# A change to a kernel

A Trainium2 kernel in raw Bass. Each change is traced through the code before it is run; then its result is given, and at the end why.

## The inputs

From the reference program:

~~~python
D_MODEL = 1024
BATCH = 1
SEQ = 256
DEPTH = 2
N_MIXERS = 2
N_MLSTM_LAYERS = (DEPTH + N_MIXERS - 1) // N_MIXERS
N_ATTN_LAYERS = DEPTH // N_MIXERS
MLSTM_HEADS = 4
MLSTM_QK_DIM = D_MODEL // (2 * MLSTM_HEADS)
MLSTM_V_DIM = D_MODEL // MLSTM_HEADS
MLSTM_CHUNK = 128
MLSTM_N_GATES = 4 * MLSTM_HEADS
MLSTM_IN_WIDTH = 2 * MLSTM_HEADS * MLSTM_QK_DIM + 2 * D_MODEL + MLSTM_N_GATES
FGATE_BIAS_LO = 3.0
FGATE_BIAS_HI = 6.0
ATTN_HEAD_DIM = 64
ATTN_Q_HEADS = D_MODEL // ATTN_HEAD_DIM
ATTN_KV_HEADS = 4
ATTN_GROUP = ATTN_Q_HEADS // ATTN_KV_HEADS
WINDOW = 128
ATTN_BLOCK = 128
ATTN_IN_WIDTH = (ATTN_Q_HEADS + 2 * ATTN_KV_HEADS) * ATTN_HEAD_DIM
ROPE_THETA = 10000.0
D_FF = -(-(8 * D_MODEL) // (3 * 256)) * 256
EPS = 1e-6
DEPTH_2 = 1
N_META = 16
BLOCK_Q = 128
RMS_EPS = 1e-6
MLA_HEADS = 16
MLA_Q_RANK = 256
MLA_KV_RANK = 128
MLA_NOPE_DIM = 64
MLA_ROPE_DIM = 32
MLA_V_DIM = 64
MLA_WIDTH = MLA_HEADS * MLA_V_DIM
FOX_HEADS = 16
FOX_HEAD_DIM = 64
def setup_inputs(seed=0):
    out = dict(first_inputs(seed))
    for name, value in second_inputs(seed + 1).items():
        if name != "x":
            out[name + "_2"] = value
    return out
def setup_inputs(seed=0):
    import zlib
    import numpy as np
    out = dict(_drawn_inputs(seed))
    spreads = {}
    factors = {'mlstm_norm_w': 3.129, 'attn_sink': 40.634, 'norm_ffn_w': 3.12}
    for name, (base, spread) in spreads.items():
        noise = np.random.default_rng([zlib.crc32(name.encode()), seed]).standard_normal(out[name].shape)
        drawn = base * np.exp(spread * noise) if base else spread * noise
        out[name] = __import__('jax').numpy.asarray(drawn.astype(out[name].dtype))
    for name, factor in factors.items():
        out[name] = (out[name] * factor).astype(out[name].dtype)
    return out
~~~

## The kernel

This version passes the check below. Parts that the changes do not touch are left out, as marked.

~~~python
from contextlib import ExitStack
import numpy as np
import concourse.bass as bass
from concourse import mybir
from concourse.alu_op_type import AluOpType as ALU
F32 = mybir.dt.float32
F32R = mybir.dt.float32r
I32 = mybir.dt.int32
ACT = mybir.ActivationFunctionType
AX = mybir.AxisListType.X
P = 128
R = 2
S = P * R
M = 16
L = M + S
D = 1024
KT = D // P
CH = 512
# ... lines 19 to 22 left out
HD = 64
NH = 16
FB = 11
TWO_PI = 2.0 * np.pi
# ... lines 27 to 34 stand in the diff
_at = 0
for _name, _n in (("norm_mix0", 8), ("norm_mix1", 8), ("norm_ffn0", 8), ("norm_ffn1", 8), ("mlstm_norm", 8),
                  ("pre_norm", 8), ("q_norm", 2), ("kv_norm", 1), ("b_gate", 4), ("fox_b", 1), ("inv_freq", 1),
                  ("sign", 1), ("sink", 16)):
# ... lines 39 to 41 left out
L0_CONST = 2 * P + H0 * P
# ... lines 43 to 48 stand in the diff
    keys += [(n, c, r) for n in ("mv", "mo", "mout") for c in range(2) for r in range(R)]
# ... lines 50 to 53 left out
    keys += [("ffn1", f, r) for f in range(FB) for r in range(R)]
# ... lines 55 to 79 stand in the diff
        ("fk", 3): C_FK, ("fk", 7): C_FK + 1, ("fq", 3): C_FQ, ("fq", 7): C_FQ + 1}
# ... lines 81 to 91 stand in the diff
    ST[_name] = _at
# ... lines 93 to 99 stand in the diff
            return ctx.enter_context(nc.sbuf_tensor(name, shape, dt))
        def sem(name):
# ... lines 102 to 107 stand in the diff
        s_raw = sb("s_raw", [P, 2, D])
# ... lines 109 to 115 left out
        ident = sb("ident", [P, P])
# ... lines 117 to 122 left out
        def ar(off, *shape):
            n = int(np.prod(shape))
            v = arena[:, off:off + n]
            names = "abcd"[:len(shape)]
            if len(shape) == 1:
                return v
            return v.rearrange(f"p ({' '.join(names)}) -> p {' '.join(names)}", **dict(zip(names[1:], shape[1:])))
        def pcol(name, k=0, n=1):
            return par[:, PC[name] + k:PC[name] + k + n]
        y_hi = s_hi[:, :, :].rearrange("p a b -> p (a b)").rearrange("p (k t) -> p k t", k=KT)
        y_lo = s_lo[:, :, :].rearrange("p a b -> p (a b)").rearrange("p (k t) -> p k t", k=KT)
# ... lines 134 to 137 left out
        XN = ar(4224, R, D)
# ... lines 139 to 154 left out
        aqT, akT, a_v, a_mask = ar(0, 8, S), ar(2048, 2, S), ar(2560, R, S), ar(3072, R, S)
        cosT, sinT, a_o = ar(3584, S), ar(3840, S), ar(6272, R, D)
        a_sw, a_tmp, ang = ar(8320, 2, S), ar(8832, 2, S), ar(9344, 3, S)
        pos_i = ar(11648, S).bitcast(I32)
        a_sm, a_pt = ar(10112, 2, R, S), ar(11136, 4, P)
        fkT, fqT, f_v, f_vm = ar(0, 8, L), ar(2176, 8, S), s_raw[:, :, :], ar(6272, D)
        kT, v_m, v_mm = ar(7296, NH, L), ar(11648, R, D), ar(13696, D)
        o_fox, y_mix = ar(7296, R, D), ar(9344, R, D)
        q_h, sm, pt = ar(14720, 2, S), ar(15232, 2, 416), ar(16064, 640)
        b2c, b2k = ar(16704, L + S), ar(15232, L + P)
        c_mask, q_tab, k_tab, k_sum = b2c[:, 0:L], b2c[:, L:], b2k[:, 0:L], b2k[:, L:]
        cn, cqn = ar(0, 3, KC0), ar(1392, 3, 384)
# ... lines 167 to 173 stand in the diff
        w_hi_ok, w_lo_ok = sem("w_hi_ok"), sem("w_lo_ok")
        s_landed = [sem("s_landed0"), sem("s_landed1")]
        s_hi_ok, s_lo_ok, s_used = sem("s_hi_ok"), sem("s_lo_ok"), sem("s_used")
        acc_ready = [sem("acc_ready0"), sem("acc_ready1")]
        acc_free = [sem("acc_free0"), sem("acc_free1")]
        tp_ready, st_hi_ok, st_lo_ok = sem("tp_ready"), sem("st_hi_ok"), sem("st_lo_ok")
# ... lines 180 to 188 left out
        def landed(i):
            return 16 * (i + 1)
        block = ctx.enter_context(nc.Block())
        gr_ok, fa_ok, fe_ok, rows_ok, mc_ps, mc_ok = (sem(n) for n in ("gr_ok", "fa_ok", "fe_ok", "rows_ok", "mc_ps", "mc_ok"))
        kn_ps, kn_ok, bc_ps, t_ok, in_ps, ei_ok = (sem(n) for n in ("kn_ps", "kn_ok", "bc_ps", "t_ok", "in_ps", "ei_ok"))
        s0_ps, wt_ok, sd_ok, kw_ok, c_ps, c_ok, qi_ok = (sem(n) for n in ("s0_ps", "wt_ok", "sd_ok", "kw_ok", "c_ps", "c_ok", "qi_ok"))
        n_ps, rd_ok, hf_ok, n_done, hs_ok, va_ok = (sem(n) for n in ("n_ps", "rd_ok", "hf_ok", "n_done", "hs_ok", "va_ok"))
        ang_ok, tab_ok, sw_ok, rot_ok = (sem(n) for n in ("ang_ok", "tab_ok", "sw_ok", "rot_ok"))
# ... lines 197 to 206 stand in the diff
            def main_half(c, g):
                dst = w_raw[:, g, :, :].rearrange("p k n -> p (k n)")
                sp.dma_start(dst, w_main[c, g]).then_inc(w_landed[g], 16)
# ... lines 210 to 251 left out
        def _(pool):
# ... lines 253 to 259 left out
            pool.dma_start(a_mask, c_l1.rearrange("p (r s) -> p r s", r=R)).then_inc(c1_landed, 16)
            pool.dma_start(pos_i[:, :], pos_d.to_broadcast([P, S])).then_inc(pos_landed, 16)
            pool.wait_ge(h_ready, 3)
            pool.dma_start(b2c, c_b2[:, 0:L + S]).then_inc(c2_landed, 16)
# ... lines 264 to 284 stand in the diff
        def _(pe):
# ... lines 286 to 318 left out
# ... lines 319 to 331 stand in the diff
                        ins = pe.transpose(b[:, M + r * P:M + (r + 1) * P], src(r, k), ident[:, :])
                    ins.then_inc(tp_ready, 1)
            def st_wait(name, k=None):
                pe.wait_ge(st_lo_ok, ST[name] + (ST_TILES[name] if k is None else k + 1))
# ... lines 336 to 436 left out
                def turn(f):
                    for r in range(R):
                        pe.wait_ge(acc_free[(n0 + r) % 2], (n0 + r) // 2 + f + 1)
                    for ks in range(2):
                        for r in range(R):
                            ins = pe.transpose(bank[2][:, ks * S + r * P:ks * S + (r + 1) * P],
                                               ffn_nat[:, 1, r, ks * P:(ks + 1) * P], ident[:, :])
                    ins.then_inc(g_tp, 1)
# ... lines 445 to 477 left out
            def a_scores(n):
# ... lines 479 to 494 stand in the diff
                                           a_sm[:, n % 2, r, kt * P:(kt + 1) * P], ident[:, :])
# ... lines 496 to 517 stand in the diff
# ... lines 518 to 551 left out
            def mla_query(n):
                b = acc_wait(("uq", n))
                u = U_Q + n // 4
                pe.wait_ge(s_lo_ok, u + 1)
                for ks in range(2):
                    a = ks * CH + (n % 4) * P
# ... lines 558 to 572 stand in the diff
                pe.transpose(bank[5][:, 2 * P:3 * P], s_[:, 2 * M + 2 * P:416], ident[:, :])
                pe.transpose(bank[6][0:M, 0:P], s_[:, 0:M], ident[:, :])
                pe.transpose(bank[6][0:M, P:2 * P], s_[:, M + P:2 * M + P], ident[:, :]).then_inc(pt_ps, 1)
            def values(n, v, vm):
                pe.wait_ge(pt_ok, n + 1)
                pe.wait_ge(ptm_ok, n - A2 + 1)
                pe.wait_ge(o_ok, n)
                pe.matmul(bank[7][:, 0:HD], pt[0:M, 384:384 + P], vm, start=True, stop=False)
                pe.matmul(bank[7][:, 0:HD], pt[:, 0:P], v(0), start=False, stop=True)
                pe.matmul(bank[7][:, HD:2 * HD], pt[0:M, 384 + P:640], vm, start=True, stop=False)
                pe.matmul(bank[7][:, HD:2 * HD], pt[:, P:2 * P], v(0), start=False, stop=False)
                pe.matmul(bank[7][:, HD:2 * HD], pt[:, 2 * P:3 * P], v(1), start=False, stop=True).then_inc(o_ps, 1)
            def rider(key, half):
                kind = key[0]
                if kind in ("fk", "fq"):
                    b = key[1]
                    c = (C_FK if kind == "fk" else C_FQ) + b // 4
# ... lines 590 to 596 stand in the diff
                       moved=M if y else 0)
            def riders(keys, half):
                if len(keys) == 2:
# ... lines 600 to 638 stand in the diff
# ... lines 639 to 643 left out
        def _(act):
            def split_main(c, slot):
                for g in range(2):
                    act.wait_ge(w_landed[g], 16 * c + 16)
                    act.activation(w_hi[:, slot, 4 * g:4 * g + 4, :], w_raw[:, g, :, :], ACT.Copy).then_inc(w_hi_ok, 1)
            def split_side(u, after=None):
                act.wait_ge(s_landed[u % 2], 16 * (u // 2 + 1))
                if after is not None:
                    act.wait_ge(acc_ready[USE[after] % 2], USE[after] // 2 + 1)
                act.activation(s_hi[:, u % 2, :], s_raw[:, u % 2, :], ACT.Copy).then_inc(s_hi_ok, 1)
            def acc_in(key):
                n = USE[key]
                act.wait_ge(acc_ready[n % 2], n // 2 + 1)
                return acc[n % 2]
            def freed(ins, key):
                ins.then_inc(acc_free[USE[key] % 2], 1)
                if key in LAST and LAST[key] + 2 < N_CHUNKS:
                    split_main(LAST[key] + 2, LAST[key] % 2)
# ... lines 662 to 673 stand in the diff
                act.drain()
                act.activation(stat[:, 16:16 + n], stat[:, 16:16 + n], ACT.Exp, scale=-0.5).then_inc(root_ok, 1)
            def sums(name, src, after, value, meta=None):
                act.wait_ge(after, value)
# ... lines 678 to 756 left out
                def gate(f):
                    for r in range(R):
                        act.wait_ge(acc_ready[(n0 + r) % 2], (n0 + r) // 2 + f + 1)
                        act.activation(ffn_nat[:, 0, r, :], acc[(n0 + r) % 2][:, 0:256], ACT.Silu).then_inc(silu_ok, 1)
# ... lines 761 to 804 left out
            def exps(n, tiles, s0, sink=None):
                act.wait_ge(nm_ok, n + 1)
                for r in range(R):
                    ins = act.activation(tiles(r), tiles(r), ACT.Exp, bias=small[:, s0 + 2 + r:s0 + 3 + r],
                                         accum_out=small[:, s0 + 4 + r:s0 + 5 + r])
# ... lines 810 to 817 stand in the diff
# ... lines 818 to 847 left out
            for i, t in enumerate((2, 0, 1)):
                for cc in range(2):
                    if t == 2:
                        carry(v_mm[0:M, cc * CH:(cc + 1) * CH], ("uv", i, cc), rows=M)
                    else:
# ... lines 853 to 872 stand in the diff
                        act.wait_ge(s_lo_ok, N_UNITS)
                    cols = slice(key[1] * CH, (key[1] + 1) * CH)
                    if key[2] == 0:
# ... lines 876 to 885 stand in the diff
                    gate_in(key)
            def meta_turned(n):
# ... lines 888 to 917 stand in the diff
# ... lines 918 to 920 left out
        def _(dve):
# ... lines 922 to 929 left out
            def after_key(key):
                if key in LAST and LAST[key] + 2 < N_CHUNKS:
                    rest_main(LAST[key] + 2, LAST[key] % 2)
            def acc_in(key):
# ... lines 934 to 944 stand in the diff
                        ins = dve.scalar_tensor_tensor(out=lo(k), in0=src, scalar=scale(k), in1=hi(k),
                                                       op0=ALU.mult, op1=ALU.subtract)
                    ins.then_inc(st_lo_ok, 1)
# ... lines 948 to 1170 left out
            def rotated(i, key, out):
# ... lines 1172 to 1176 left out
                dve.tensor_tensor(out, a_tmp[:, i % 2, :], a_sw[:, i % 2, :], ALU.add).then_inc(rot_ok, 1)
                after_key(key)
            for b in range(2):
                rotated(b, ("ak", b), akT[:, b, :])
# ... lines 1181 to 1187 stand in the diff
                for r in range(R):
# ... lines 1189 to 1192 left out
                if sink is None:
# ... lines 1194 to 1200 stand in the diff
                    dve.tensor_tensor(den, den, small[:, s0 + 6:s0 + 8], ALU.add)
                    dve.drain()
# ... lines 1203 to 1223 stand in the diff
            scaled_rows(h).then_inc(xn_ready, 1)
# ... lines 1225 to 1243 left out
            fr = [f_row[0:NH, i, :] for i in range(4)]
# ... lines 1245 to 1251 left out
            dve.wait_ge(f2_ok, 1)
            dve.drain()
            dve.scalar_tensor_tensor(out=fr[1], in0=fr[0], scalar=0.0, in1=fr[2], op0=ALU.min, op1=ALU.subtract)
# ... lines 1255 to 1261 stand in the diff
                    b = acc_in(("uk", p))
                    dve.tensor_copy(kT[0:64, 2 * p, :], b[0:64, 0:L])
                    dve.tensor_copy(kT[0:64, 2 * p + 1, :], b[64:P, 0:L]).then_inc(acc_free[USE[("uk", p)] % 2], 1)
            rest_side(U_Q)
# ... lines 1266 to 1336 stand in the diff
# ... lines 1337 to 1342 left out
def main_chunks(i):
    def cols(w, idx=None):
# ... lines 1345 to 1366 left out
# ... lines 1367 to 1373 stand in the diff
HEADS = [8 * g + j + 4 * e for g in range(2) for j in range(4) for e in range(2)]
def side_units(i):
    g = i["mlstm_w_in"][0][:, 3072:]
    gates = np.zeros((D, P), g.dtype)
# ... lines 1378 to 1429 left out
def kernel(**inputs):
# ... lines 1431 to 1434 left out
    rows = np.stack([np.broadcast_to(i["norm_final_w"], (P, D)), np.broadcast_to(i["post_norm_g_2"][0], (P, D))])
# ... lines 1436 to 1440 left out
# ... lines 1441 to 1448 stand in the diff
~~~

## The check

Each version is built for the chip and then run in the instruction-level simulator with its race detector on. The run must end, and the outputs must be finite and agree with the reference within bounds. A version can fail by a data race, a semaphore race, a deadlock, NaN or inf, wrong values, a read of memory that it has not written, or a refusal by the build. The simulator fills memory that was never written with NaN and refuses most reads of bytes that still belong to an earlier tile.

## Change 1, to the kernel above

~~~diff
--- before.py
+++ after.py
@@ -27,8 +27,9 @@
 C_MQ, C_MK, C_MV, C_MO, C_MOUT = 0, 1, 2, 4, 6
 C_FFN = (8, 24)
 C_AKV, C_AQ, C_AOUT = 19, 20, 22
-C_C0, C_FK, C_FQ, C_FV, C_ZM, C_BRM, C_GA, C_ZF, C_BRF, C_GB, C_OUT = 35, 36, 38, 40, 42, 44, 46, 48, 50, 52, 54
+C_C0, C_FK, C_FQ, C_FV, C_ZM, C_GA, C_BRM, C_ZF, C_GB, C_BRF, C_OUT = 35, 36, 38, 40, 42, 44, 46, 48, 49, 52, 54
 N_CHUNKS = 56
+STRIDE = {"zf": 2, "gb": 2}
 U_GATES, U_DOWN, U_K, U_V, U_Q = 0, (1, 23), 45, 46, 47
 N_UNITS = 51
 PC = {}
@@ -43,6 +44,15 @@
 L1_CONST = R * S
 B2_CONST = L + S + L + P
 KC0 = 464
+def token_major(name, cs=(0, 1), ts=(0, 1)):
+    return [[(name, c, t)] for c in cs for t in ts]
+RIDERS = [[("fk", 2 * n), ("fk", 2 * n + 1)] for n in range(4)]
+RIDERS += [[("fq", 2 * n), ("fq", 2 * n + 1)] for n in range(4)]
+RIDERS += token_major("fv", ts=(0, 1, 2)) + token_major("zm")
+RIDERS += token_major("ga") + token_major("brm") + token_major("zf", (0,)) + token_major("gb", (0,))
+RIDERS += [[] for _ in range(2 * NH - len(RIDERS))]
+MLA_TURNS = {18: (0, 1), 19: (2, 3), 20: (4, 5), 21: (6, 7)}
+TAIL_KEYS = [("zf", 1, r) for r in range(R)] + [("gb", 1, r) for r in range(R)] + [("brf", c, r) for c in range(2) for r in range(R)]
 def acc_plan():
     keys = [("gates",)]
     keys += [("mq", b) for b in range(4)] + [("mk", b) for b in range(4)]
@@ -55,25 +65,14 @@
     keys += [("c0", t) for t in range(3)]
     keys += [("uk", p) for p in range(8)] + [("uv", t, c) for t in range(3) for c in range(2)]
     keys += [("uq", 0)]
-    for n in range(NH):
-        if n + 1 < NH:
-            keys.append(("uq", n + 1))
-        keys += MLA_RIDERS[n]
-    for n in range(NH):
-        keys += FOX_RIDERS[n]
-    keys += [("zf", 1, r) for r in range(R)]
-    keys += [(n, c, r) for n in ("brf", "gb", "out") for c in range(2) for r in range(R)]
+    keys += [("uq", 1), ("uq", 2)]
+    for n in range(2 * NH):
+        if n + 3 < NH:
+            keys.append(("uq", n + 3))
+        keys += RIDERS[n]
+    keys += TAIL_KEYS + [("out", c, r) for c in range(2) for r in range(R)]
     assert len(set(keys)) == len(keys)
     return {k: n for n, k in enumerate(keys)}
-MLA_RIDERS = [[("fk", 2 * n), ("fk", 2 * n + 1)] for n in range(4)]
-MLA_RIDERS += [[("fq", 2 * n), ("fq", 2 * n + 1)] for n in range(4)]
-MLA_RIDERS += [[("fv", c, t)] for c in range(2) for t in range(3)]
-MLA_RIDERS += [[("zm", 0, r)] for r in range(R)]
-FOX_RIDERS = [[("zm", 1, r)] for r in range(R)]
-FOX_RIDERS += [[("brm", c, r)] for c in range(2) for r in range(R)]
-FOX_RIDERS += [[("ga", c, r)] for c in range(2) for r in range(R)]
-FOX_RIDERS += [[("zf", 0, r)] for r in range(R)]
-FOX_RIDERS += [[], [], [], []]
 USE = acc_plan()
 ST_TILES = {"x0": 8, "m_out": 8, "f0": 8, "x1": 8, "a_out": 8, "f1": 8, "u": 8, "cqkv": 3, "o_mla": 8, "o_fox": 8, "mixed": 8}
 LAST = {("mq", 3): C_MQ, ("mk", 3): C_MK, ("av", 1): C_AKV, ("aq", 3): C_AQ, ("aq", 7): C_AQ + 1, ("c0", 2): C_C0,
@@ -81,11 +80,12 @@
 for _name, _c in (("mv", C_MV), ("mo", C_MO), ("mout", C_MOUT), ("aout", C_AOUT), ("zm", C_ZM), ("brm", C_BRM),
                   ("ga", C_GA), ("zf", C_ZF), ("brf", C_BRF), ("gb", C_GB), ("out", C_OUT)):
     for _j in range(2):
-        LAST[(_name, _j, 1)] = _c + _j
+        LAST[(_name, _j, 1)] = _c + _j * STRIDE.get(_name, 1)
 for _j in range(2):
     LAST[("fv", _j, 2)] = C_FV + _j
-ZN = {k: i for i, k in enumerate([("zm", c, r) for c in range(2) for r in range(R)] + [("ga", c, r) for c in range(2) for r in range(R)]
-                                 + [("zf", c, r) for c in range(2) for r in range(R)] + [("gb", c, r) for c in range(2) for r in range(R)])}
+ZN = {k: i for i, k in enumerate([("zm", c, r) for c in range(2) for r in range(R)] + [("zf", c, r) for c in range(2) for r in range(R)])}
+def z_count(i):
+    return i + 1 + (4 if i >= 4 else 0)
 ST = {}
 _at = 0
 for _name, _n in ST_TILES.items():
@@ -93,7 +93,7 @@
     _at += _n
 Z_FINAL = 18
 RMS = {n: i for i, n in enumerate(("x0", "hs", "f0", "x1", "f1", "fin", "u", "cqkv", "post"))}
-def two_blocks(nc, w_main, w_side, params, rows, c_l0, c_l1, c_b2, ident_d, x_d, meta_d, pos_d, negcum_d, out_d):
+def two_blocks(nc, w_main, w_side, params, rows, c_l0, c_l1, c_b2, ident_d, x_d, meta_d, pos_d, out_d):
     ctx = ExitStack()
     with ctx:
         def sb(name, shape, dt=F32):
@@ -102,6 +102,9 @@
             return ctx.enter_context(nc.semaphore(name))
         bank = [ctx.enter_context(nc.psum_tensor(f"bank{i}", [P, 512], F32)) for i in range(8)]
         acc, tp = bank[0:2], bank[2:4]
+        sc_bank, o_bank = (bank[4], bank[3]), (bank[7], bank[2])
+        def tp_bank(n):
+            return bank[2] if ST["o_mla"] <= n < ST["o_fox"] + 4 else tp[n % 2]
         w_raw = sb("w_raw", [P, 2, 4, CH])
         w_hi = sb("w_hi", [P, 2, KT, CH], F32R)
         w_lo = sb("w_lo", [P, 2, KT, CH], F32R)
@@ -167,7 +170,7 @@
         hm, um = ar(13696, D), ar(11648, D)
         kp, f_row = ar(2560, L), ar(2832, 4, L)
         o_mla = XN
-        cum, mc = ar(11648, 2, 2, L), ar(12736, 2, 2, 416)
+        ncum = v_mm[64:64 + NH, 0:L]
         z_t = ffn_nat[:, :, :, :].rearrange("p a r n -> p a (r n)")
         row_g = ar(6272, D)
         w_landed = [sem("w_landed0"), sem("w_landed1")]
@@ -197,10 +200,9 @@
         sc_ps, nm_ok, p_ok, pt_ps, pt_ok, ptm_ok, o_ps, o_ok = (
             sem(n) for n in ("sc_ps", "nm_ok", "p_ok", "pt_ps", "pt_ok", "ptm_ok", "o_ps", "o_ok"))
         k_ok = sem("k_ok")
-        f_ps, f1_ok, f2_ok, ncum_ok, ncum_stored, kpe_ps, kp_ok, kr_ps = (
-            sem(n) for n in ("f_ps", "f1_ok", "f2_ok", "ncum_ok", "ncum_stored", "kpe_ps", "kp_ok", "kr_ps"))
-        cum_landed = [sem("cum_landed0"), sem("cum_landed1")]
-        mc_made, th_ok, z_ok = sem("mc_made"), sem("th_ok"), sem("z_ok")
+        f_ps, f1_ok, f2_ok, ncum_ok, kpe_ps, kp_ok, kr_ps = (
+            sem(n) for n in ("f_ps", "f1_ok", "f2_ok", "ncum_ok", "kpe_ps", "kp_ok", "kr_ps"))
+        th_ok, z_ok = sem("th_ok"), sem("z_ok")
         A1, A2, A3 = 0, NH, 2 * NH
         @block.sync
         def _(sp):
@@ -264,21 +266,6 @@
             pool.dma_start(b2k, c_b2[:, L + S:]).then_inc(c2_landed, 16)
             pool.dma_start(hm[0:M, :], meta_d).then_inc(meta_landed, 16)
             pool.dma_start(row_g, rows[0]).then_inc(rowg_landed[0], 16)
-            pool.wait_ge(ncum_ok, 1)
-            pool.dma_start(negcum_d, f_row[0:NH, 3, :]).then_inc(ncum_stored, 16)
-            pool.wait_ge(ncum_stored, 16)
-            pool.wait_ge(o_ok, A3)
-            for p in range(8):
-                if p >= 2:
-                    pool.wait_ge(nm_ok, A3 + 2 * (p - 2) + 2)
-                pool.dma_start(cum[:, p % 2, :, :],
-                               negcum_d[2 * p:2 * p + 2, :].rearrange("(a b) l -> a b l", a=1).to_broadcast([P, 2, L])
-                               ).then_inc(cum_landed[p % 2], 16)
-                pool.wait_ge(cum_landed[p % 2], landed(p // 2))
-                for t, (a, b, k0) in enumerate(((0, M + P, P), (M + P, 416, 0))):
-                    pool.tensor_tensor(mc[:, p % 2, :, a:b], cum[:, p % 2, :, 0:b - a],
-                                       c_mask[:, k0:L].rearrange("p (a l) -> p a l", a=1).to_broadcast([P, 2, b - a]),
-                                       ALU.add).then_inc(mc_made, 1)
             pool.wait_ge(o_ok, 3 * NH)
             pool.dma_start(row_g, rows[1]).then_inc(rowg_landed[1], 16)
         @block.tensor
@@ -319,13 +306,13 @@
             def evacuated(*keys):
                 for key in keys:
                     pe.wait_ge(acc_free[USE[key] % 2], USE[key] // 2 + 1)
-            def to_stationary(name, src, sem_, value, meta=None):
+            def to_stationary(name, src, sem_, value, meta=None, ks=None):
                 pe.wait_ge(sem_, value)
-                for k in range(ST_TILES[name]):
+                for k in range(ST_TILES[name]) if ks is None else ks:
                     n = ST[name] + k
                     if n >= 2:
-                        pe.wait_ge(st_lo_ok, n - 1)
-                    b = tp[n % 2]
+                        pe.wait_ge(st_lo_ok, n if tp_bank(n) is tp_bank(n - 1) else n - 1)
+                    b = tp_bank(n)
                     if meta is not None:
                         pe.transpose(b[:, 0:M], meta(k), ident[0:M, 0:M])
                     for r in range(R):
@@ -479,16 +466,14 @@
                 a = 64 * (n % 2)
                 if n == 0:
                     pe.wait_ge(rot_ok, 10)
-                if n:
-                    pe.wait_ge(nm_ok, n)
-                for r in range(R):
-                    ins = pe.matmul(bank[4][:, r * S:(r + 1) * S], aqT[a:a + HD, n // 2, r * P:(r + 1) * P],
+                if n >= 2:
+                    pe.wait_ge(nm_ok, n - 1)
+                for r in range(R):
+                    ins = pe.matmul(sc_bank[n % 2][:, r * S:(r + 1) * S], aqT[a:a + HD, n // 2, r * P:(r + 1) * P],
                                     akT[a:a + HD, n // 8, :], start=True, stop=True)
                 ins.then_inc(sc_ps, 1)
             def a_turn(n):
                 pe.wait_ge(p_ok, n + 1)
-                if n:
-                    pe.wait_ge(pt_ok, n)
                 for r in range(R):
                     for kt in range(2):
                         ins = pe.transpose(bank[5][:, (kt * 2 + r) * P:(kt * 2 + r + 1) * P],
@@ -496,22 +481,25 @@
                 ins.then_inc(pt_ps, 1)
             def a_values(n):
                 pe.wait_ge(pt_ok, n + 1)
-                if n:
-                    pe.wait_ge(o_ok, n)
+                if n >= 2:
+                    pe.wait_ge(o_ok, n - 1)
                 else:
                     evacuated(("av", 0), ("av", 1))
                 g = 2 * (n // 8) + n % 2
                 for r in range(R):
                     for kt in range(2):
-                        ins = pe.matmul(bank[7][:, r * HD:(r + 1) * HD], a_pt[:, kt * 2 + r, :],
+                        ins = pe.matmul(o_bank[n % 2][:, r * HD:(r + 1) * HD], a_pt[:, kt * 2 + r, :],
                                         a_v[:, kt, g * HD:(g + 1) * HD], start=(kt == 0), stop=(kt == 1))
                 ins.then_inc(o_ps, 1)
+            a_scores(0)
+            a_scores(1)
             for n in range(NH + 1):
+                if n + 2 < NH:
+                    a_scores(n + 2)
+                if n:
+                    a_values(n - 1)
                 if n < NH:
-                    a_scores(n)
-                if n:
-                    a_turn(n - 1)
-                    a_values(n - 1)
+                    a_turn(n)
             to_stationary("a_out", lambda r, k: a_o[:, r, k * P:(k + 1) * P], o_ok, NH)
             st_wait("a_out")
             for c in range(2):
@@ -558,15 +546,17 @@
                     ins = mm3(b[:, 0:S], s_hi[:, u % 2, a:a + P], s_lo[:, u % 2, a:a + P],
                               cst_h[:, ks, M:L], cst_l[:, ks, M:L], ks == 0, ks == 1)
                 done(ins, ("uq", n))
-            def scores(n, q, k):
-                pe.wait_ge(nm_ok, n)
-                pe.matmul(bank[4][:, 0:M + P], q(0), k(M + P), start=True, stop=True)
-                pe.matmul(bank[4][:, M + P:416], q(1), k(L), start=True, stop=True).then_inc(sc_ps, 1)
+            def scores(n, q, k, gates=False):
+                pe.wait_ge(nm_ok, n - 1)
+                b = sc_bank[n % 2]
+                for r, (a, e) in enumerate(((0, M + P), (M + P, 416))):
+                    ins = pe.matmul(b[:, a:e], q(r), k(e - a), start=True, stop=not gates)
+                    if gates:
+                        ins = pe.matmul(b[:, a:e], ident[64:64 + NH, 64 + n - A3:65 + n - A3].to_broadcast([NH, P]),
+                                        ncum[:, 0:e - a], start=False, stop=True)
+                ins.then_inc(sc_ps, 1)
             def turn(n):
                 pe.wait_ge(p_ok, n + 1)
-                pe.wait_ge(pt_ok, n)
-                if n > A2:
-                    pe.wait_ge(ptm_ok, n - A2)
                 s_ = sm[:, n % 2, :]
                 pe.transpose(bank[5][:, 0:P], s_[:, M:M + P], ident[:, :])
                 pe.transpose(bank[5][:, P:2 * P], s_[:, 2 * M + P:2 * M + 2 * P], ident[:, :])
@@ -590,7 +580,7 @@
                     part_b(c, key, b % 4, 0 if kind == "fk" else M)
                     return
                 c = {"fv": C_FV, "zm": C_ZM, "brm": C_BRM, "ga": C_GA, "zf": C_ZF, "brf": C_BRF, "gb": C_GB,
-                     "out": C_OUT}[kind] + key[1]
+                     "out": C_OUT}[kind] + key[1] * STRIDE.get(kind, 1)
                 t = (2, 0, 1)[key[2]] if kind == "fv" else key[2]
                 y = kind in ("brm", "brf", "out")
                 part_a(c, key, t, 4 * half, 4 * half + 4, sh=y_hi if y else x_hi, sl=y_lo if y else x_lo,
@@ -600,39 +590,56 @@
                     rider(keys[half], 0)
                 elif keys:
                     rider(keys[0], half)
-            mla_query(0)
-            for n in range(NH):
-                if n == 0:
-                    pe.wait_ge(k_ok, 1)
-                    evacuated(("uk", 6), ("uk", 7))
-                evacuated(("uq", n))
-                scores(A2 + n, lambda r: q_h[:, n % 2, r * P:(r + 1) * P], lambda e: kT[:, n, 0:e])
-                if n + 1 < NH:
-                    mla_query(n + 1)
-                riders(MLA_RIDERS[n], 0)
+            def head_scores(n):
+                if n < NH:
+                    evacuated(("uq", n))
+                    scores(A2 + n, lambda r: q_h[:, n % 2, r * P:(r + 1) * P], lambda e: kT[:, n, 0:e])
+                else:
+                    a, i = 64 * (n % 2), (n - NH) // 2
+                    scores(A2 + n, lambda r: fqT[a:a + HD, i, r * P:(r + 1) * P], lambda e: fkT[a:a + HD, i, 0:e], True)
+            def head_values(n):
+                cols = slice(n % NH * HD, (n % NH + 1) * HD)
+                if n < NH:
+                    values(A2 + n, lambda r: v_m[:, r, cols], v_mm[0:M, cols])
+                else:
+                    values(A2 + n, lambda r: f_v[:, r, cols], f_vm[0:M, cols])
+            def o_mla_turn(k):
+                to_stationary("o_mla", lambda r, k: o_mla[:, r, k * P:(k + 1) * P], z_ok, 4, ks=(k,))
+            for n in range(3):
+                mla_query(n)
+            pe.wait_ge(k_ok, 1)
+            evacuated(("uk", 6), ("uk", 7))
+            for n in range(2):
+                head_scores(n)
+            evacuated(("uv", 2, 0), ("uv", 2, 1))
+            for n in range(2 * NH):
+                if n == NH - 2:
+                    pe.wait_ge(ncum_ok, 1)
+                if n + 2 < 2 * NH:
+                    head_scores(n + 2)
+                if n + 3 < NH:
+                    mla_query(n + 3)
+                if n == min(j for j in range(2 * NH) if RIDERS[j] and RIDERS[j][0][0] == "brm"):
+                    st_wait("o_mla")
+                riders(RIDERS[n], 0)
+                if n:
+                    head_values(n - 1)
                 turn(A2 + n)
-                riders(MLA_RIDERS[n], 1)
-                if n == 0:
-                    evacuated(("uv", 2, 0), ("uv", 2, 1))
-                values(A2 + n, lambda r: v_m[:, r, n * HD:(n + 1) * HD], v_mm[0:M, n * HD:(n + 1) * HD])
-            for n in range(NH):
-                a = 64 * (n % 2)
-                if n == 0:
-                    evacuated(("fv", 1, 1), ("fv", 1, 2))
-                if n == 2:
-                    to_stationary("o_mla", lambda r, k: o_mla[:, r, k * P:(k + 1) * P], z_ok, 4)
-                    st_wait("o_mla")
-                scores(A3 + n, lambda r: fqT[a:a + HD, n // 2, r * P:(r + 1) * P], lambda e: fkT[a:a + HD, n // 2, 0:e])
-                riders(FOX_RIDERS[n], 0)
-                turn(A3 + n)
-                riders(FOX_RIDERS[n], 1)
-                values(A3 + n, lambda r: f_v[:, r, n * HD:(n + 1) * HD], f_vm[0:M, n * HD:(n + 1) * HD])
-            for r in range(R):
+                if n in MLA_TURNS:
+                    o_mla_turn(MLA_TURNS[n][0])
+                riders(RIDERS[n], 1)
+                if n in MLA_TURNS:
+                    o_mla_turn(MLA_TURNS[n][1])
+            head_values(2 * NH - 1)
+            def o_fox_turn(ks, value):
+                to_stationary("o_fox", lambda r, k: o_fox[:, r, k * P:(k + 1) * P], z_ok, value, ks=ks)
+            o_fox_turn(range(4), 10)
+            for key in TAIL_KEYS[:4]:
                 for half in range(2):
-                    rider(("zf", 1, r), half)
-            to_stationary("o_fox", lambda r, k: o_fox[:, r, k * P:(k + 1) * P], z_ok, 12)
+                    rider(key, half)
+            o_fox_turn(range(4, 8), 12)
             st_wait("o_fox")
-            for name in ("brf", "gb", "out"):
+            for name in ("brf", "out"):
                 if name == "out":
                     to_stationary("mixed", lambda r, k: y_mix[:, r, k * P:(k + 1) * P], z_ok, 16)
                     st_wait("mixed")
@@ -662,12 +669,12 @@
             def carry(out, key, width=CH, scale=1.0, rows=P):
                 b = acc_in(key)
                 freed(act.activation(out, b[0:rows, 0:width], ACT.Copy, scale=scale), key)
-            def split_st(name, hi, scale=None, a=M):
-                for k in range(ST_TILES[name]):
+            def split_st(name, hi, scale=None, a=M, ks=None):
+                for k in range(ST_TILES[name]) if ks is None else ks:
                     n = ST[name] + k
                     act.wait_ge(tp_ready, n + 1)
                     sc = 1.0 if scale is None else scale(k)
-                    act.activation(hi(k), tp[n % 2][:, a:L], ACT.Copy, scale=sc).then_inc(st_hi_ok, 1)
+                    act.activation(hi(k), tp_bank(n)[:, a:L], ACT.Copy, scale=sc).then_inc(st_hi_ok, 1)
             def root(name, n):
                 act.wait_ge(var_ok, RMS[name] + 1)
                 act.activation(stat[:, 16:16 + n], stat[:, 8:8 + n], ACT.Ln)
@@ -810,8 +817,13 @@
                 if sink is not None:
                     ins = act.activation(small[:, s0 + 6:s0 + 8], small[:, s0 + 2:s0 + 4], ACT.Exp, bias=sink)
                 ins.then_inc(p_ok, 1)
-            for n in range(NH):
-                exps(n, lambda r: a_sm[:, n % 2, r, :], 8 * (n % 2), pcol("sink", n))
+            for n in range(-1, NH):
+                if n + 1 < NH:
+                    m = n + 1
+                    exps(m, lambda r: a_sm[:, m % 2, r, :], 8 * (m % 4), pcol("sink", m))
+                if n >= 0:
+                    act.wait_ge(pt_ps, n + 1)
+                    act.activation(a_pt[:, :, :], bank[5][:, :].rearrange("p (a b) -> p a b", a=4), ACT.Copy).then_inc(pt_ok, 1)
             split_st("a_out", x_tile(x_hi))
             for c in range(2):
                 act.wait_ge(acc_ready[USE[("aout", c, 1)] % 2], USE[("aout", c, 1)] // 2 + 1)
@@ -853,20 +865,24 @@
                         carry(v_m[:, t, cc * CH:(cc + 1) * CH], ("uv", i, cc))
             split_side(U_Q + 1, after=("uv", 2, 1))
             def gate_in(key):
-                i = ZN[key]
                 b = acc_in(key)
-                if i >= 2:
-                    act.wait_ge(z_ok, i - 1)
-                act.activation(z_t[:, i % 2, :], b[:, :], ACT.Tanh, scale=0.5).then_inc(th_ok, 1)
-                if key in LAST and LAST[key] + 2 < N_CHUNKS:
-                    split_main(LAST[key] + 2, LAST[key] % 2)
+                if key in ZN:
+                    i = ZN[key]
+                    if i >= 2:
+                        act.wait_ge(z_ok, z_count(i - 2))
+                    act.activation(z_t[:, i % 2, :], b[:, :], ACT.Tanh, scale=0.5).then_inc(th_ok, 1)
+                    if key in LAST and LAST[key] + 2 < N_CHUNKS:
+                        split_main(LAST[key] + 2, LAST[key] % 2)
+                    return
+                out = y_mix if key[0] == "ga" else XN
+                freed(act.activation(out[:, key[2], key[1] * CH:(key[1] + 1) * CH], b[:, :], ACT.Tanh, scale=0.5), key)
             def rider(key):
                 kind = key[0]
                 if kind == "fk":
                     carry(fkT[:, key[1], :], key, L)
                 elif kind == "fq":
                     if key[1] == 0:
-                        act.wait_ge(ncum_stored, 16)
+                        act.wait_ge(ncum_ok, 1)
                     carry(fqT[:, key[1], :], key, S, HD ** -0.5)
                 elif kind == "fv":
                     if key[1:] == (0, 0):
@@ -876,10 +892,10 @@
                         carry(f_vm[0:M, cols], key, rows=M)
                     else:
                         carry(f_v[:, key[2] - 1, cols], key)
-                elif kind == "brm":
-                    carry(y_mix[:, key[2], key[1] * CH:(key[1] + 1) * CH], key, scale=0.5)
-                elif kind == "brf":
-                    carry(XN[:, key[2], key[1] * CH:(key[1] + 1) * CH], key, scale=0.5)
+                elif kind in ("brm", "brf"):
+                    if key in LAST and LAST[key] + 2 < N_CHUNKS:
+                        acc_in(key)
+                        split_main(LAST[key] + 2, LAST[key] % 2)
                 elif kind == "out":
                     carry(o_fox[:, key[2], key[1] * CH:(key[1] + 1) * CH], key)
                 else:
@@ -888,30 +904,35 @@
                 act.wait_ge(pt_ps, n + 1)
                 act.wait_ge(o_ps, n)
                 act.activation(pt[0:M, 384:640], bank[6][0:M, 0:2 * P], ACT.Copy).then_inc(ptm_ok, 1)
+            def head_exps(n):
+                s_ = sm[:, n % 2, :]
+                exps(A2 + n, lambda r: s_[:, 0:M + P] if r == 0 else s_[:, M + P:416], 8 * (n % 4))
+            head_exps(0)
             for n in range(2 * NH):
-                keys = MLA_RIDERS[n] if n < NH else FOX_RIDERS[n - NH]
-                s_ = sm[:, n % 2, :]
-                exps(A2 + n, lambda r: s_[:, 0:M + P] if r == 0 else s_[:, M + P:416], 8 * (n % 2))
-                if n == NH + 2:
-                    pass
+                keys = RIDERS[n]
+                if n + 1 < 2 * NH:
+                    head_exps(n + 1)
                 if len(keys) == 2:
                     rider(keys[0])
                 meta_turned(A2 + n)
+                if n in MLA_TURNS:
+                    split_st("o_mla", lambda k: y_hi[:, k, :], ks=MLA_TURNS[n][0:1])
                 if keys:
                     rider(keys[-1])
-                if n in (3, 7):
-                    split_side(U_Q + 2 + n // 4, after=("uq", n))
-                if n == NH + 1:
-                    split_st("o_mla", lambda k: y_hi[:, k, :])
-            for r in range(R):
-                rider(("zf", 1, r))
-            split_st("o_fox", lambda k: y_hi[:, k, :])
-            for name in ("brf", "gb", "out"):
-                if name == "out":
-                    split_st("mixed", lambda k: y_hi[:, k, :])
-                for c in range(2):
-                    for r in range(R):
-                        rider((name, c, r))
+                if n in MLA_TURNS:
+                    split_st("o_mla", lambda k: y_hi[:, k, :], ks=MLA_TURNS[n][1:2])
+                if n in (1, 5):
+                    split_side(U_Q + 2 + n // 4, after=("uq", 3 + n // 4 * 4))
+            split_st("o_fox", lambda k: y_hi[:, k, :], ks=range(4))
+            for key in TAIL_KEYS[:4]:
+                rider(key)
+            split_st("o_fox", lambda k: y_hi[:, k, :], ks=range(4, 8))
+            for key in TAIL_KEYS[4:]:
+                rider(key)
+            split_st("mixed", lambda k: y_hi[:, k, :], lambda k: 0.5)
+            for c in range(2):
+                for r in range(R):
+                    rider(("out", c, r))
             act.drain()
             for r in range(R):
                 ins = act.activation(XN[:, r, :], o_fox[:, r, :], ACT.Square, accum_out=stat[:, r:r + 1])
@@ -934,11 +955,11 @@
                 n = USE[key]
                 dve.wait_ge(acc_ready[n % 2], n // 2 + 1)
                 return acc[n % 2]
-            def rest_st(name, hi, lo, scale=None, a=M):
-                for k in range(ST_TILES[name]):
+            def rest_st(name, hi, lo, scale=None, a=M, ks=None):
+                for k in range(ST_TILES[name]) if ks is None else ks:
                     n = ST[name] + k
                     dve.wait_ge(st_hi_ok, n + 1)
-                    src = tp[n % 2][:, a:L]
+                    src = tp_bank(n)[:, a:L]
                     if scale is None:
                         ins = dve.tensor_tensor(lo(k), src, hi(k), ALU.subtract)
                     else:
@@ -1181,7 +1202,8 @@
             after_key(("av", 1))
             for b in range(8):
                 rotated(2 + b, ("aq", b), aqT[:, b, :])
-            def masked(n, tiles, sources, masks, s0, scale=1.0, sink=None):
+            def masked(n, tiles, sources, masks, scale=1.0, sink=None):
+                s0 = 8 * (n % 4)
                 dve.wait_ge(sc_ps, n + 1)
                 if n >= 2:
                     dve.wait_ge(pt_ps, n - 1)
@@ -1194,7 +1216,8 @@
                     dve.tensor_scalar(nm, mx, -1.0, None, ALU.mult).then_inc(nm_ok, 1)
                 else:
                     dve.tensor_scalar(nm, mx, sink, -1.0, ALU.max, ALU.mult).then_inc(nm_ok, 1)
-            def attended(n, out, s0, sink=False):
+            def attended(n, out, sink=False):
+                s0 = 8 * (n % 4)
                 dve.wait_ge(p_ok, n + 1)
                 den = small[:, s0 + 4:s0 + 6]
                 if sink:
@@ -1203,21 +1226,17 @@
                 dve.reciprocal(small[:, s0 + 6:s0 + 8], den)
                 dve.wait_ge(o_ps, n + 1)
                 dve.drain()
-                dve.tensor_tensor(out, bank[7][:, 0:R * HD].rearrange("p (r e) -> p r e", r=R),
+                dve.tensor_tensor(out, (bank[7] if n >= A2 else o_bank[n % 2])[:, 0:R * HD].rearrange("p (r e) -> p r e", r=R),
                                   small[:, s0 + 6:s0 + 8].rearrange("p (r e) -> p r e", e=1).to_broadcast([P, R, HD]),
                                   ALU.mult).then_inc(o_ok, 1)
             dve.wait_ge(c1_landed, 16)
-            for n in range(NH + 1):
-                if n < NH:
-                    masked(n, lambda r: a_sm[:, n % 2, r, :], lambda r: bank[4][:, r * S:(r + 1) * S],
-                           lambda r: a_mask[:, r, :], 8 * (n % 2), HD ** -0.5, pcol("sink", n))
-                if n:
-                    m = n - 1
-                    dve.wait_ge(pt_ps, m + 1)
-                    if m:
-                        dve.wait_ge(o_ps, m)
-                    dve.tensor_copy(a_pt[:, :, :], bank[5][:, :].rearrange("p (a b) -> p a b", a=4)).then_inc(pt_ok, 1)
-                    attended(m, a_o[:, :, m * HD:(m + 1) * HD], 8 * (m % 2), sink=True)
+            for n in range(-1, NH + 1):
+                if n + 1 < NH:
+                    m = n + 1
+                    masked(m, lambda r: a_sm[:, m % 2, r, :], lambda r: sc_bank[m % 2][:, r * S:(r + 1) * S],
+                           lambda r: a_mask[:, r, :], HD ** -0.5, pcol("sink", m))
+                if n >= 1:
+                    attended(n - 1, a_o[:, :, (n - 1) * HD:n * HD], sink=True)
             rest_st("a_out", x_tile(x_hi), x_tile(x_lo))
             residual("aout")
             rstd("f1", [(R, D)])
@@ -1255,7 +1274,7 @@
             dve.drain()
             dve.tensor_tensor_scan(fr[2], fr[3], fr[1], 0.0, ALU.mult, ALU.add)
             dve.drain()
-            dve.tensor_scalar(fr[3], fr[2], -1.0, None, ALU.mult).then_inc(ncum_ok, 1)
+            dve.tensor_scalar(ncum, fr[2], -1.0, None, ALU.mult).then_inc(ncum_ok, 1)
             rest_st("cqkv", x_tile(cst_h, 0), x_tile(cst_l, 0), lambda k: pcol("q_norm", k), a=0)
             for p in range(8):
                 if USE[("uk", p)] % 2 == 1:
@@ -1266,71 +1285,77 @@
             rest_side(U_Q + 1)
             def query(n):
                 b = acc_in(("uq", n))
-                dve.wait_ge(sc_ps, A2 + n - 1)
+                if n >= 2:
+                    dve.wait_ge(sc_ps, A2 + n - 1)
                 dve.tensor_tensor(q_h[:, n % 2, :], b[:, 0:S], q_tab, ALU.mult).then_inc(acc_free[USE[("uq", n)] % 2], 1)
             def gate(key):
-                if key[0] not in ("zm", "zf", "ga", "gb"):
+                if key[0] not in ("zm", "zf", "brm", "brf"):
                     return
-                i, c, r = ZN[key], key[1], key[2]
+                c, r = key[1], key[2]
                 cols = slice(c * CH, (c + 1) * CH)
-                z, t = acc[USE[key] % 2], z_t[:, i % 2, :]
-                dve.wait_ge(th_ok, i + 1)
-                if key[0] in ("zm", "zf"):
+                if key in ZN:
+                    i, z = ZN[key], acc[USE[key] % 2]
+                    t = z_t[:, i % 2, :]
+                    dve.wait_ge(th_ok, i + 1)
                     out = (o_mla if key[0] == "zm" else o_fox)[:, r, cols]
                     dve.scalar_tensor_tensor(out=t, in0=t, scalar=1.0, in1=z[:, :], op0=ALU.add,
                                              op1=ALU.mult).then_inc(acc_free[USE[key] % 2], 1)
                     dve.drain()
                     dve.scalar_tensor_tensor(out=out, in0=t, scalar=0.5, in1=out, op0=ALU.mult, op1=ALU.mult).then_inc(z_ok, 1)
                     return
-                dve.engine_nop().then_inc(acc_free[USE[key] % 2], 1)
-                if key[0] == "ga":
-                    out = y_mix[:, r, cols]
-                    dve.scalar_tensor_tensor(out=out, in0=t, scalar=1.0, in1=out, op0=ALU.add, op1=ALU.mult).then_inc(z_ok, 1)
+                b, y = acc_in(key), y_mix[:, r, cols]
+                g = y if key[0] == "brm" else XN[:, r, cols]
+                gate_key = ("ga" if key[0] == "brm" else "gb", c, r)
+                dve.wait_ge(acc_free[USE[gate_key] % 2], USE[gate_key] // 2 + 1)
+                ins = dve.scalar_tensor_tensor(out=g, in0=g, scalar=1.0, in1=b[:, :], op0=ALU.add, op1=ALU.mult)
+                ins.then_inc(acc_free[USE[key] % 2], 1)
+                if key[0] == "brm":
+                    dve.drain().then_inc(z_ok, 1)
                 else:
-                    out = y_mix[:, r, cols]
-                    dve.scalar_tensor_tensor(out=t, in0=t, scalar=1.0, in1=XN[:, r, cols], op0=ALU.add, op1=ALU.mult)
                     dve.drain()
-                    dve.tensor_tensor(out, out, t, ALU.add).then_inc(z_ok, 1)
-            query(0)
+                    dve.tensor_tensor(y, y, g, ALU.add).then_inc(z_ok, 1)
+            def head_masked(n):
+                s_ = sm[:, n % 2, :]
+                b = sc_bank[n % 2]
+                masked(A2 + n, lambda r: s_[:, 0:M + P] if r == 0 else s_[:, M + P:416],
+                       lambda r: b[:, 0:M + P] if r == 0 else b[:, M + P:416],
+                       lambda r: c_mask[:, P:L] if r == 0 else c_mask)
+            def head_out(n):
+                attended(A2 + n, (o_mla if n < NH else o_fox)[:, :, n % NH * HD:(n % NH + 1) * HD])
+            for n in range(3):
+                query(n)
+            head_masked(0)
             for n in range(2 * NH):
-                mla = n < NH
-                keys = MLA_RIDERS[n] if mla else FOX_RIDERS[n - NH]
-                s_ = sm[:, n % 2, :]
-                if mla:
-                    masks = lambda r: c_mask[:, P:L] if r == 0 else c_mask
-                else:
-                    p, e = (n - NH) // 2, n % 2
-                    dve.wait_ge(mc_made, 2 * p + 2)
-                    masks = lambda r: mc[:, p % 2, e, 0:M + P] if r == 0 else mc[:, p % 2, e, M + P:416]
-                masked(A2 + n, lambda r: s_[:, 0:M + P] if r == 0 else s_[:, M + P:416],
-                       lambda r: bank[4][:, 0:M + P] if r == 0 else bank[4][:, M + P:416], masks, 8 * (n % 2))
-                if n + 1 < NH:
-                    query(n + 1)
-                dve.wait_ge(pt_ps, A2 + n + 1)
-                dve.wait_ge(o_ps, A2 + n)
-                dve.tensor_copy(pt[:, 0:384], bank[5][:, 0:384]).then_inc(pt_ok, 1)
+                keys = RIDERS[n]
+                if n + 1 < 2 * NH:
+                    head_masked(n + 1)
+                if n + 3 < NH:
+                    query(n + 3)
                 if len(keys) == 2:
                     after_key(keys[0])
-                out = o_mla[:, :, n * HD:(n + 1) * HD] if mla else o_fox[:, :, (n - NH) * HD:(n - NH + 1) * HD]
-                attended(A2 + n, out, 8 * (n % 2))
+                if n:
+                    head_out(n - 1)
+                dve.wait_ge(pt_ps, A2 + n + 1)
+                dve.tensor_copy(pt[:, 0:384], bank[5][:, 0:384]).then_inc(pt_ok, 1)
+                if n in MLA_TURNS:
+                    rest_st("o_mla", lambda k: y_hi[:, k, :], lambda k: y_lo[:, k, :], ks=MLA_TURNS[n][0:1])
                 if keys:
                     gate(keys[-1])
                     after_key(keys[-1])
-                if n in (3, 7):
+                if n in MLA_TURNS:
+                    rest_st("o_mla", lambda k: y_hi[:, k, :], lambda k: y_lo[:, k, :], ks=MLA_TURNS[n][1:2])
+                if n in (1, 5):
                     rest_side(U_Q + 2 + n // 4)
-                if n == NH + 1:
-                    rest_st("o_mla", lambda k: y_hi[:, k, :], lambda k: y_lo[:, k, :])
-            for r in range(R):
-                gate(("zf", 1, r))
-                after_key(("zf", 1, r))
-            rest_st("o_fox", lambda k: y_hi[:, k, :], lambda k: y_lo[:, k, :])
-            for name in ("brf", "gb", "out"):
-                if name == "out":
-                    rest_st("mixed", lambda k: y_hi[:, k, :], lambda k: y_lo[:, k, :])
-                for c in range(2):
-                    for r in range(R):
-                        gate((name, c, r))
-                        after_key((name, c, r))
+            head_out(2 * NH - 1)
+            rest_st("o_fox", lambda k: y_hi[:, k, :], lambda k: y_lo[:, k, :], ks=range(4))
+            for key in TAIL_KEYS[:4]:
+                gate(key)
+                after_key(key)
+            rest_st("o_fox", lambda k: y_hi[:, k, :], lambda k: y_lo[:, k, :], ks=range(4, 8))
+            for key in TAIL_KEYS[4:]:
+                gate(key)
+                after_key(key)
+            rest_st("mixed", lambda k: y_hi[:, k, :], lambda k: y_lo[:, k, :], lambda k: 0.5)
             rstd("post", [(R, D)])
             dve.wait_ge(rowg_landed[1], 16)
             for r in range(R):
@@ -1367,7 +1392,8 @@
     cq, ckv, kpe, zm, fq, fk, fv, fl, zf, ga, gb = seg
     swap = np.concatenate([np.arange(16, 32), np.arange(16)])
     parts += cols(np.concatenate([cq, ckv, kpe, kpe[:, swap], fl], 1))
-    for m in (fk, fq, fv, zm, i["w_br_mla_2"][0], ga, zf, i["w_br_fox_2"][0], gb, i["w_out_2"][0]):
+    turns = [zf[:, :CH], gb[:, :CH], zf[:, CH:], gb[:, CH:]]
+    for m in (fk, fq, fv, zm, ga, i["w_br_mla_2"][0], *turns, i["w_br_fox_2"][0], i["w_out_2"][0]):
         parts += cols(m)
     assert len(parts) == N_CHUNKS
     return np.stack([k_tiles(p).reshape(P, 2, 4 * CH).transpose(1, 0, 2) for p in parts])
@@ -1441,8 +1467,7 @@
     arrays = {k: np.ascontiguousarray(v) for k, v in arrays.items()}
     nc = bacc.Bacc("TRN2", target_bir_lowering=False, num_devices=1)
     aps = [nc.dram_tensor(k, v.shape, mybir.dt.from_np(v.dtype), kind="ExternalInput").ap() for k, v in arrays.items()]
-    negcum = nc.dram_tensor("negcum_dram", (NH, L), F32, kind="Internal").ap()
     out = nc.dram_tensor("out_dram", (S, D), F32, kind="ExternalOutput").ap()
-    two_blocks(nc, *aps, negcum, out)
+    two_blocks(nc, *aps, out)
     r = run_bass_kernel_spmd(nc, [arrays], core_ids=[0])
     return r.results[0]["out_dram"].reshape(1, S, D)
~~~

### Trace

1. Hunks in order.
- Chunk numbers: ZM 42, GA 44, BRM 46, ZF 48/50, GB 49/51, BRF 52, OUT 54, through `STRIDE`.
- `RIDERS`, `MLA_TURNS`, `TAIL_KEYS`, `acc_plan`, `LAST`, `ZN` and `z_count` are rebuilt.
- `negcum_d` goes. `sc_bank` is banks 4/3, `o_bank` is banks 7/2, and `tp_bank` is added. `cum`/`mc` are replaced by `ncum = v_mm[64:80, 0:L]`.
- Pool: the mask building is removed.
- PE: attention, MLA and FoX loops run scores two heads ahead, and the gate bias becomes a matmul. `o_mla` turns are spread out and the `o_fox` turn is split.
- ACT: it now copies `a_pt`, and the ga/gb tanh goes into `y_mix`/`XN`.
- DVE: `small` gets four slots, the loops are skewed, and the brm/brf products are new. The mixed tiles are scaled by 0.5.
- Host: `turns` order; no internal DRAM tensor.

2. Do chunk order and use order agree? Riders: fk n=0..3, fq 4..7, fv 8..13, zm 14..17, ga 18..21, brm 22..25, zf0 26,27, gb0 28,29, then two empty. Host order gives zm 42, ga 44, brm 46, then zf0 48, gb0 49, zf1 50, gb1 51, brf 52, out 54, total 56. `LAST[("zf",0,1)]`=48 and `LAST[("zf",1,1)]`=50 match. Agreed.

3. Does the accumulator order on PE match `USE`? Prologue uq0, uq1, uq2; then per n `mla_query(n + 3)` and the riders; tail zf1, gb1, brf, out. Plan: uq0; uq1, uq2; uq(n+3) and `RIDERS[n]`; `TAIL_KEYS`; out. Equal.

4. Attention. `a_scores(n+2)` waits `nm_ok` ≥ n+1, so masked(n) has read the same bank. DVE masked(n+1) wants `sc_ps` n+2, from PE trip n-1, and `pt_ps` n, from a_turn(n-1). First trips: s0, s1; trip 0 does s2 (nm_ok 1) and turn 0 (p_ok 1); trip 1 does s3, values 0, turn 1. Last, trip 16: values 15 only. No cycle.

5. Is `a_pt` overwritten under values(n-1)? The copy, now on ACT, lost the `o_ps` wait but has `act.wait_ge(pt_ps, n + 1)`, raised by turn(n), which follows values(n-1) on PE. The Trainium skill's TensorE page has matmuls start and complete in program order, so this closes. Bank 5 is read before turn(n) because values(n-1) waits `pt_ok` n. In `o_bank`, values(n) waits `o_ok` n-1, so attended(n-2) has left.

6. `pt_ok` is raised by ACT 16 times, then by DVE. DVE's 17th follows `pt_ps` 17, from turn(16), after a_values(15) saw `pt_ok` 16. Ordered.

7. MLA prologue. uq2 needs uq0's accumulator, freed by DVE query(0). query(2) waits `sc_ps` ≥ 17, raised by head_scores(0), which needs uq0 evacuated and `nm_ok` 15. head_scores(1) needs query(1). Then masked(0). No cycle. Mid trip 5: query(8) shares `q_h` slot 0 with head 6, and its wait is 16+7=23, so heads 0..6 are done. Good.

8. Removed waits in `turn`: head_values(n-1) now precedes it, waiting `pt_ok` 16+n and `ptm_ok` n. `pt`: DVE head_out(n-1) waits `o_ps` 16+n before the copy. At n=0 there is no earlier MLA reader.

9. Side units: at n=1 ACT waits for uq3 (PE trip 0) and fills U_Q+2, needed by uq8 at trip 5. At n=5 it waits for uq7 (trip 4) and fills U_Q+3, needed by uq12 at trip 9. Good.

10. The fv evacuation wait is gone: do FoX values read early? zm(0,0) at trip 14 takes fv(1,1)'s accumulator and zm(0,1) at trip 15 takes fv(1,2)'s; head_values(16) is in trip 17. Closed. fk/fq accumulators are recycled before head_scores(16) in trip 14.

11. Bias matmul. `ident[64:80, 64+h]` broadcast gives lhsT[k,m]=1 for k=h, so each row adds ncum[h, 0:e-a], widths 144 and 272: what `mc` held, with c_mask now added by `masked`. Writer: `dve.tensor_scalar(ncum, fr[2], ...)`. PE waits `ncum_ok` at n=14, before head 16. Columns 13696..13967, partitions 64..79; the uv carries write `rows=M`, partitions 0..15, and meta DMA writes `hm[0:M]`. No later printed writer overlaps. fqT over `f_row`: ACT waits `ncum_ok`, after the last read.

12. For even heads rows 0..63 then rows 64..79 accumulate into one bank. Could they collide? The skill's PSUM page warns that different row tiles may not access one bank together and that software must keep them apart; nothing here waits between them. Its measured case is tiles of one tiling mode; here K is 64 and 16. Both writes are from one engine in queue order and, with K 64 and 16, not of one tiling mode, so a detector of unordered accesses should not report them. A residual risk.

13. Transposes: o_mla tiles are 59..66, o_fox 67..74. Tiles 59..70 use bank 2, waiting `st_lo_ok` n, since tile 58 is also bank 2. Tile 71 uses bank 3, whose last scores were read before z_ok 12; tile 72 waits 71, so tile 70 is read. Bank 3 stays free for scores.

14. `z_ok`: zm 1..4, brm 5..8, zf0 9,10, zf1 11,12, brf 13..16. z_count(4)=9; waits 4, 10, 12, 16 match. zm(1,0) at n=16 follows head_out(15). `z_t` slots: i=6 waits 9.

15. Memory: ga writes `y_mix` (9344..11391) over kT at trip 18; kT's last read is in trip 13. gb writes `XN` from trip 28; o_mla turns end at 21. brm waits `acc_free` of its ga key, so tanh has landed; (t+1)*b, the sum, then 0.5 in both mixed splits equals the old value. One PSUM input each.

16. Turn trips 18..21: PE turns a, rider half, turns b; ACT and DVE split a, rider, split b. Same order, no cycle. The tail follows likewise.

17. `small` now reaches column 31. Its allocation is left out, so nothing can be said.

18. Weighing: every removed wait has a printed successor. The riskiest new access is the bias matmul reading `ncum`, closed by `pe.wait_ge(ncum_ok, 1)` and the rows 64..79 placement; the row tiles of step 12 and unseen `small` remain. The forecast is a pass.

Verdict before the run: it passes the check (chance of passing: 80 in 100).

### Result

The version passed the check.

## Why change 1 passed

A near version failed with a data race:

~~~text
PsumBankConflict: PSUM bank conflict (core 0): DVE READ(bank2) and the earlier PE WRITE(bank2) both use PSUM bank 2, partitions 0-31, and nothing orders them: the earlier instruction is PE instruction #4039 and engine DVE is only synchronized with PE instructions through #4032.
Prior Instruction I-3849 :  PE Matmult out=[dt.float32@bank2_set+144:[[512, 128], [1, 128]]] in=[dt.float32@ident_set:[[128, 128], [1, 128]], dt.float32@arena_set+5248:[[17232, 128], [1, 128]]] start_tensor_calc=True stop_tensor_calc=True is_transpose=True tile_size=(128, 128) tile_position=(0, 0)  update:S[tp_ready]++1
[cut]
~~~

From that version to this one:

~~~diff
--- before.py
+++ after.py
@@ -28,6 +28,7 @@
 C_FFN = (8, 24)
 C_AKV, C_AQ, C_AOUT = 19, 20, 22
-C_C0, C_FK, C_FQ, C_FV, C_ZM, C_GA, C_BRM, C_ZF, C_GB, C_BRF, C_OUT = 35, 36, 38, 40, 42, 44, 46, 48, 50, 52, 54
+C_C0, C_FK, C_FQ, C_FV, C_ZM, C_GA, C_BRM, C_ZF, C_GB, C_BRF, C_OUT = 35, 36, 38, 40, 42, 44, 46, 48, 49, 52, 54
 N_CHUNKS = 56
+STRIDE = {"zf": 2, "gb": 2}
 U_GATES, U_DOWN, U_K, U_V, U_Q = 0, (1, 23), 45, 46, 47
 N_UNITS = 51
@@ -80,5 +81,5 @@
                   ("ga", C_GA), ("zf", C_ZF), ("brf", C_BRF), ("gb", C_GB), ("out", C_OUT)):
     for _j in range(2):
-        LAST[(_name, _j, 1)] = _c + _j
+        LAST[(_name, _j, 1)] = _c + _j * STRIDE.get(_name, 1)
 for _j in range(2):
     LAST[("fv", _j, 2)] = C_FV + _j
@@ -580,5 +581,5 @@
                     return
                 c = {"fv": C_FV, "zm": C_ZM, "brm": C_BRM, "ga": C_GA, "zf": C_ZF, "brf": C_BRF, "gb": C_GB,
-                     "out": C_OUT}[kind] + key[1]
+                     "out": C_OUT}[kind] + key[1] * STRIDE.get(kind, 1)
                 t = (2, 0, 1)[key[2]] if kind == "fv" else key[2]
                 y = kind in ("brm", "brf", "out")
@@ -1226,5 +1227,5 @@
                 dve.wait_ge(o_ps, n + 1)
                 dve.drain()
-                dve.tensor_tensor(out, o_bank[n % 2][:, 0:R * HD].rearrange("p (r e) -> p r e", r=R),
+                dve.tensor_tensor(out, (bank[7] if n >= A2 else o_bank[n % 2])[:, 0:R * HD].rearrange("p (r e) -> p r e", r=R),
                                   small[:, s0 + 6:s0 + 8].rearrange("p (r e) -> p r e", e=1).to_broadcast([P, R, HD]),
                                   ALU.mult).then_inc(o_ok, 1)
@@ -1392,5 +1393,6 @@
     swap = np.concatenate([np.arange(16, 32), np.arange(16)])
     parts += cols(np.concatenate([cq, ckv, kpe, kpe[:, swap], fl], 1))
-    for m in (fk, fq, fv, zm, ga, i["w_br_mla_2"][0], zf, gb, i["w_br_fox_2"][0], i["w_out_2"][0]):
+    turns = [zf[:, :CH], gb[:, :CH], zf[:, CH:], gb[:, CH:]]
+    for m in (fk, fq, fv, zm, ga, i["w_br_mla_2"][0], *turns, i["w_br_fox_2"][0], i["w_out_2"][0]):
         parts += cols(m)
     assert len(parts) == N_CHUNKS
~~~

The easiest place to break is the bank that `attended` reads. Attention's `a_values` alternates with `o_bank[n % 2]`, but `values`, used by MLA and FoX, still writes only `bank[7]`. This version reads `(bank[7] if n >= A2 else o_bank[n % 2])`, so reader and writer agree in both phases. Bank 2 then belongs to the transposes.

The near version read `o_bank[n % 2]` for every head, so odd heads after attention read bank 2, which `values` never wrote. The message's PE write starts at bank2+144 = M + P and reads arena+5248 = 4224 + 1024. That is row block r=1, k=0 of `o_mla`, turned in trip 18.

The DVE reader is likely `head_out(17)`, with n = 33. Its `dve.wait_ge(o_ps, n + 1)` is met by `head_values(17)`. Five transposes in `turn` and two in the `o_mla` turn follow, which fits #4032 to #4039.

The deciding rule comes from the message: a read and a write of one bank and the same partitions by two different engines must be ordered. The PSUM page states the same hazard. The kernel before the change read `bank[7]` always.

The near version's chunk numbering also disagreed with the order zf0, gb0, zf1, gb1. The message does not show that fault (not run).

The trace in hindsight. The forecast was right. The trace never reached the deciding place, though. Step 5 checks `o_bank` only for attention, and no step compares the bank that `attended` reads with the one `values` writes once n ≥ A2. Step 13 keeps bank 2 for the transposes without asking whether DVE reads it. Step 2 did close the other repaired fault, the chunk order 48, 49, 50, 51.

The pass settles, in the simulator, the size of `small` left open in step 17. Step 12's doubt about two row tiles accumulating in one bank without a wait stays open for the chip. The PSUM page reports error 1004 or wrong sums for overlapping writes of different row tiles of one tiling mode; here K is 64 and 16.

To carry over. When an output PSUM bank becomes double-buffered in one phase and a shared helper reads it in several, compare the bank written and the bank read in each phase, for even and odd indices. Then see who else uses the second bank.
